# A change to a kernel

A Trainium2 kernel in raw Bass. Each change is traced through the code before it is run; then its result is given, and at the end why.

## The inputs

From the reference program:

~~~python
D_MODEL = 1024
BATCH = 1
SEQ = 1024
DEPTH = 1
DEC_BATCH = 1
DEC_SEQ = 64
PAST_LEN = 2048
CHUNK = 64
Q_BLOCK = 128
A_HEADS = 8
NOPE_DIM = 64
ROPE_DIM = 32
V_DIM = 64
Q_LORA = 384
KV_LORA = 256
ROPE_THETA = 10000.0
SM_SCALE = (NOPE_DIM + ROPE_DIM) ** -0.5
R_HEADS = 8
R_HEAD_DIM = 64
R_WIDTH = R_HEADS * R_HEAD_DIM
DECAY_LORA = 64
AAA_LORA = 64
GATE_LORA = 128
RW_COLS = 3 * R_WIDTH + DECAY_LORA + AAA_LORA + GATE_LORA
MLA_COLS = Q_LORA + KV_LORA + ROPE_DIM
IN_COLS = MLA_COLS + RW_COLS
D_MIX = A_HEADS * V_DIM + R_WIDTH
D_FF = -(-8 * D_MODEL // (3 * 256)) * 256
RMS_EPS = 1e-6
LNX_EPS = 64e-5
kernel_name = 'hybrid_mla_rwkv7_stream_step'
~~~

The reference program's inputs, by name, type and shape:

~~~text
x_prompt: float32 [1, 1024, 1024]
x_sample: float32 [1, 64, 1024]
c_prompt: float32 [1, 1024]
c_sample: float32 [1, 1024]
cache_ckv: float32 [1, 1, 2048, 256]
cache_krope: float32 [1, 1, 2048, 32]
state_wkv: float32 [1, 1, 8, 64, 64]
state_shift: float32 [1, 1, 1792]
ada_w: float32 [1, 1024, 6144]
ada_b: float32 [1, 6144]
norm_g: float32 [1, 4, 1024]
w_in: float32 [1, 1024, 2464]
q_norm_g: float32 [1, 384]
kv_norm_g: float32 [1, 256]
w_uq: float32 [1, 384, 768]
w_uk: float32 [1, 256, 8, 64]
w_uv: float32 [1, 256, 8, 64]
rw_mu: float32 [1, 1792]
rw_w0: float32 [1, 512]
rw_w2: float32 [1, 64, 512]
rw_a0: float32 [1, 512]
rw_a2: float32 [1, 64, 512]
rw_g2: float32 [1, 128, 512]
rw_kk: float32 [1, 512]
rw_ka: float32 [1, 512]
rw_rk: float32 [1, 8, 64]
lnx_g: float32 [1, 512]
lnx_b: float32 [1, 512]
w_out: float32 [1, 1024, 1024]
w_gate: float32 [1, 1024, 2816]
w_up: float32 [1, 1024, 2816]
w_down: float32 [1, 2816, 1024]
~~~

## The kernel

This version passes the check below. Parts that the changes do not touch are left out, as marked.

~~~python
from contextlib import ExitStack, contextmanager
import numpy as np
import concourse.bass as bass
from concourse import mybir
F32 = mybir.dt.float32
F32R = mybir.dt.float32r
ALU = mybir.AluOpType
ACT = mybir.ActivationFunctionType
AX_X = mybir.AxisListType.X
P = 128
D = 1024
KD = D // P
TP = 1024
TS = 64
T = TP + TS
PAST = 2048
C = 64
HEADS = 8
PAIRS = HEADS // 2
DH = 64
ROPE = 32
QL, KVL = 384, 256
KQ, KKV = QL // P, KVL // P
RW = 512
KR = RW // P
# ... lines 26 to 29 left out
TM = T + 1
SAMPLE_COL = TP + 1
KEYS = T + PAST
SCALE = (DH + ROPE) ** -0.5
DECAY = float(np.exp(-0.5))
NEG = -1e30
CH = [(0, 364), (364, 364), (728, 360)]
CM = 363
LEVELS = 6
SF = 6
CHUNKS = TP // C
K_IDENT, K_ONES, K_BLOCK, K_GMASK, K_LEVEL, K_EYE2 = 0, 128, 256, 384, 512, 512 + LEVELS * 64
K_EPS = K_EYE2 + 64
K_CS = K_EPS + 4
K_ALL = K_CS + T
V_NORM, V_QG, V_KVG, V_MU, V_W0, V_A0, V_KK, V_KA, V_RK, V_LG, V_LB = 0, 32, 35, 37, 51, 55, 59, 63, 67, 71, 75
V_ADAB, V_C, V_SHIFT = 79, 127, 143
# ... lines 47 to 77 stand in the diff
WB = 6
class Steps:
    def __init__(self, eng, sem):
        self.eng, self.sem, self.base, self.n = eng, sem, 0, 0
    def mark(self, ins):
        ins.then_inc(self.sem, 1)
        self.n += 1
    def wait(self):
        self.eng.wait_ge(self.sem, self.base + self.n)
    def done(self, ins):
        self.mark(ins)
        self.wait()
    @contextmanager
    def loop(self, count, per):
        start = self.base + self.n
        count = count if isinstance(count, range) else range(count)
        with self.eng.Fori(count[0], count[-1] + 1) as i:
            self.base, self.n = (i * per + (start - count[0] * per) if per else start), 0
            yield i
            assert self.n == per, f"the body makes {self.n} steps, not {per}"
        self.base, self.n = start + len(count) * per, 0
def build(nc, d):
    with ExitStack() as ctx:
        def sem(name):
            return ctx.enter_context(nc.semaphore(name))
        def place(start, *tensors):
            out = []
            for name, shape, *dt in tensors:
                out.append(nc.alloc_sbuf_tensor_at(name, shape, dt[0] if dt else F32, offset=start))
                start += -(-int(np.prod(shape[1:])) * 4 // 32) * 32
            return *out, start
        (con, vec, mod, gains, cs_c, omm, oma, sh_out, sm, krope, rstd, WA) = place(
            17 * 1024,
# ... lines 111 to 117 stand in the diff
            WA, ("wraw0", tile), ("wraw1", tile), ("whi0", tile, F32R), ("whi1", tile, F32R), ("wlo0", tile, F32R), ("wlo1", tile, F32R))
        wraw, whi, wlo = [wraw0, wraw1], [whi0, whi1], [wlo0, wlo1]
        hhi, hlo, R2 = place(R1, ("hhi", [P, KD, T], F32R), ("hlo", [P, KD, T], F32R))
        END = nc.sbuf_usable_end
        sq = [P, 4, 364]
        x1, s0, s1, r0, r1, end = place(R2, ("x1", [P, KD, T]), ("sq1_0", sq), ("sq1_1", sq), ("mrow0", [P, P]), ("mrow1", [P, P]))
        sq1, mrow = [s0, s1], [r0, r1]
        assert end <= END
        *slab, end = place(R1, *((f"slab{u}", [P, KD, 512]) for u in range(EARLY)))
        assert end <= R2
        cq, ckv, raw0, raw1, mix, end = place(R2, ("cq", [P, KQ, T]), ("ckv", [P, KKV, T]), ("raw0", [P, TM + 1]), ("raw1", [P, TM + 1]),
# ... lines 129 to 131 left out
        RAW_AT = R2 + (KQ + KKV) * T * 4
        MIX_AT = RAW_AT + 2 * (-(-(TM + 1) * 4 // 32) * 32)
        lw, kk, bb, sqr, rn, w2a2, g2, end = place(R1, ("lw", [P, KR, TM]), ("kk", [P, KR, TM]), ("bb", [P, KR, TM]), ("sqr", [P, TM]),
                                                   ("rn", [P, TM]), ("w2a2", [P, RW]), ("g2", [P, RW]))
        assert end <= R2
        sl0, sl1, end = place(WA, ("sq_lat0", sq), ("sq_lat1", sq))
        sq_lat = [sl0, sl1]
        bn0, bn1, go0, go1, tmp, end = place(WA, ("bn0", [P, TM]), ("bn1", [P, TM]), ("go0", [P, TM]), ("go1", [P, TM]), ("tmp", [P, TM]))
        bonus, gout = [bn0, bn1], [go0, go1]
        assert end <= R1
        cum, pinc0, pneg, bk, ar0, vv, gm0, tt0, xt, bktm0, uv, st0, st1, rhs, end = place(
# ... lines 143 to 148 left out
        assert end <= R1
        gm1, end = place(WA - T * 4, ("gm1", [P, 2, PAIRS, 2 * C]))
        assert end <= WA
        nlev, tt1, end = place(RAW_AT, ("nlev", [P, LEVELS, PAIRS, C]), ("tt1", [P, 2, PAIRS, C]))
        assert end <= MIX_AT
        past, kt0, kt1, qt0, qt1, vt, aw, pinc1, end = place(
            R1, ("past", [P, KKV, PAST]), ("kt0", [P, KEYS]), ("kt1", [P, KEYS]), ("qt0", [P, T]), ("qt1", [P, T]), ("vt", [P, 25, P]), ("aw", [P, 1280]),
# ... lines 156 to 167 stand in the diff
        yt, _ = place(R2, ("yt", [P, KR, T]))
        bon, gat, end = place(MIX_AT, ("bon", [P, KR, T]), ("gat", [P, KR, T]))
        assert end <= OATT_AT
        yn, ysq0, ysq1, LATE_AT = place(R1, ("yn", [P, KR, T]), ("ysq0", [P, T]), ("ysq1", [P, T]))
        ysq = [ysq0, ysq1]
        l0, l1, r0, r1, end = place(LATE_AT, ("late0", [P, KD, 512]), ("late1", [P, KD, 512]), ("mrow2", [P, P]), ("mrow3", [P, P]))
        late, late_row = [l0, l1], [r0, r1]
        assert end <= R2
        m1, x2, s0, s1, end = place(R2, ("m1", [P, KD, T]), ("x2", [P, KD, T]), ("sq2_0", sq), ("sq2_1", sq))
        sq2 = [s0, s1]
        assert end <= END
        acc, ahi, alo, draw, dhi0, dhi1, dlo0, dlo1, sil0, sil1, sil2, end = place(
# ... lines 180 to 184 left out
        x3, _ = place(R1, ("x3", [P, KD, T]))
        s0, s1, end = place(R1 + KD * T * 4, ("sq3_0", sq), ("sq3_1", sq))
        assert end <= R2
        sq3 = [s0, s1]
        ps = ctx.enter_context(nc.psum_tensor("ps", [P, 8, 512], F32))
        ident = con[:, K_IDENT:K_IDENT + P]
# ... lines 191 to 197 left out
        cs = con[:, K_CS:K_CS + T]
# ... lines 199 to 237 left out
        past_in, aw_in = sem("past_in"), sem("aw_in")
        krope_put = sem("krope_put")
        ka_ev, kd_ev, kp_mm = sem("k_even_evicted"), sem("k_odd_evicted"), sem("k_mm")
# ... lines 241 to 246 stand in the diff
        acc_zero = sem("acc_zero")
# ... lines 248 to 264 left out
        def load_weight(eng, m, u, first=False):
# ... lines 266 to 268 left out
        def split_hi(act, m, u, first=False):
# ... lines 270 to 290 left out
        for r, (name, (k, _)) in enumerate(NORMS.items()):
# ... lines 292 to 317 left out
        def norm_root(act, name, c):
# ... lines 319 to 326 left out
            nc.scalar.activation(rstd[:, a:a + n], ps[:, 6 + q % 2, 0:n], ACT.Sqrt, bias=eps_rms, scale=1.0 / width).then_inc(root_ready, 1)
        def norm_recip(dve, name, c):
            a, n = CH[c]
            q = chunk_no[name] + c
# ... lines 331 to 336 stand in the diff
        def slots(emit, numbers, first=0):
            return (unit for x in numbers for unit in emit(first + x, x % 2))
        def slot_units(numbers):
            return sum(SLOT_UNITS if x < SLOTS - 1 else LAST_SLOT_UNITS for x in numbers)
        def over_tiles(ap2, k):
            return ap2.unsqueeze(1).broadcast_to([P, k, ap2.shape[1]])
        def interleave(one, costs, other, steps_other):
            done, work = 0, 0
            for cost in costs:
                next(one)
                work += cost
                while done * sum(costs) < work * steps_other:
                    next(other)
                    done += 1
            assert next(one, None) is None and next(other, None) is None
        FIRST_SLOTS, MID_SLOTS, LAST_SLOTS = range(0, 5), range(1, 5), range(SLOTS - 5, SLOTS)
        block = ctx.enter_context(nc.Block())
        @block.sync
        def _(sp):
            for u in range(2):
                sp.sem_inc(y_sent[u], 16)
            sp.dma_start(con[:, :], d["table"]).then_inc(const_in, 16)
# ... lines 359 to 418 left out
            for e in range(2):
                sp.dma_start(kt[e][64:96, T:KEYS], d["krope_t"]).then_inc(past_in, 16)
            sp.dma_start(state[1][:, :, :].rearrange("p a b -> p (a b)"), d["state0"]).then_inc(state_in, 16)
            def store_y(i, u):
                sp.wait_ge(c_yev, i + 1 + 1)
                sp.dma_start(d["y_chunks"][i, :, :], ybuf[u][:, :, :].rearrange("p a b -> p (a b)")).then_inc(y_sent[u], 16)
            def slot_moves(s, x, hp, aw_at):
                if x == aw_at:
                    sp.wait_ge(vp_mm, 7 * hp + 7)
                    sp.dma_start(aw[:, :], d["att_w"][hp + 1, :, :]).then_inc(aw_in, 16)
# ... lines 429 to 435 left out
            with sp.Fori(1, PAIRS - 1) as hp:
                for x in MID_SLOTS:
                    slot_moves(4 * hp + x, x, hp, 2)
            for x in LAST_SLOTS[:-1]:
                slot_moves(x, x, PAIRS - 1, None)
            sp.wait_ge(c_sev, CHUNKS + 1)
            sp.dma_start(d["wkv"][0, :, :], state[0][:, :, :].rearrange("p a b -> p (a b)")).then_inc(state_out, 16)
# ... lines 443 to 449 stand in the diff
                sp.wait_ge(y_sent[u], 16 * (CHUNKS // 2 + 1 - u) + 16)
# ... lines 451 to 507 left out
        def _(pool):
# ... lines 509 to 523 left out
            def prepare(f, u):
# ... lines 525 to 527 left out
                for e in range(2):
                    r = slice(64 * e, 64 * e + 64)
                    k_half = bk[r, :, C * (1 - e):C * (1 - e) + C]
                    nc.gpsimd.tensor_tensor(k_half, cin[u][r, 4, :, :], pneg[r, :, :], ALU.mult).then_inc(c_k, 1)
            def slot_pool(s, u):
                if not isinstance(s, int) or s <= CHUNKS:
                    pool.wait_ge(c_gm, 2 * s + 2 + 1)
                    pool.wait_ge(c_xmm, LEVELS * s + 1)
                    for l in range(LEVELS):
                        for e in range(2):
                            r = slice(64 * e, 64 * e + 64)
                            lv = con[r, K_LEVEL + C * l:K_LEVEL + C * l + C].unsqueeze(1).broadcast_to([64, PAIRS, C])
                            nc.gpsimd.tensor_tensor(nlev[r, l, :, :], gm[u][r, e, :, 0:C], lv, ALU.mult).then_inc(c_lev, 1)
# ... lines 541 to 550 left out
            with pool.Fori(0, CHUNKS // 2 - 1) as s2:
                for x in (1, 2):
# ... lines 553 to 559 stand in the diff
            pool.wait_ge(lo_ready, 6)
            nc.gpsimd.memset(acc[:, :, :], 0.0).then_inc(acc_zero, 1)
        @block.scalar
        def _(act):
# ... lines 564 to 638 left out
                def place(c):
                    a, n = CH[c]
                    if c < 2:
                        return [(raw[u][:, 1 + a:1 + a + n], 0, n)]
                    return [(raw[u][:, 1 + a:1 + TP], 0, TP - a), (raw[u][:, TM + 1 - TS:TM + 1], TP - a, TS)]
# ... lines 644 to 726 left out
            def slot_scalar(s, u):
# ... lines 728 to 743 left out
                nc.scalar.copy(vz[u][64:128, :, 0:64], v3[64:128, :, 0:64]).then_inc(c_tm, 1)
# ... lines 745 to 763 left out
                for l in range(4, LEVELS):
# ... lines 765 to 819 stand in the diff
                    act.wait_ge(var_mm, j - 1)
# ... lines 821 to 839 left out
            for j in range(KR):
                act.wait_ge(y_norm, j + 1)
                nc.scalar.activation(yt[:, j, :], yt[:, j, :], ACT.Identity, bias=vec[:, V_LB + j:V_LB + j + 1],
# ... lines 843 to 849 stand in the diff
                nc.scalar.copy(dst, src).then_inc(osplit_hi, 1)
# ... lines 851 to 866 left out
            def down_hi(g, u):
                act.wait_ge(d_in, 16 * (2 * g + u + 1))
                act.wait_ge(down_ready, 24 * g + 1)
                nc.scalar.copy(dhi[u][:, :], draw[:, :]).then_inc(d_hi, 1)
# ... lines 871 to 918 left out
        def _(dve):
# ... lines 920 to 944 left out
            def gain(which, at0, plus, last=False):
                g = vec[:, V_NORM + 8 * which:V_NORM + 8 * which + 8].unsqueeze(2).broadcast_to([P, 8, 2])
                ins = nc.vector.scalar_tensor_tensor(out=gains[:, which, :, :], in0=mod[:, at0:at0 + 8, :], scalar=plus, in1=g,
# ... lines 948 to 1064 left out
            def slot_vector(s, u):
# ... lines 1066 to 1095 left out
                for l in range(4, LEVELS):
                    invert_level(s, u, l)
# ... lines 1098 to 1164 stand in the diff
                    dve.wait_ge(mean_mm, 3 * j + c + 1)
                    ins = nc.vector.scalar_tensor_tensor(out=yt[:, j, a:a + n], in0=ps[:, c, 0:n], scalar=-1.0 / DH, in1=yt[:, j, a:a + n],
                                                         op0=ALU.mult, op1=ALU.add)
                    if c < 2:
                        step.mark(ins)
# ... lines 1170 to 1172 left out
            for j in range(KR):
# ... lines 1174 to 1176 left out
                nc.vector.tensor_tensor(yt[:, j, :], yt[:, j, :], yn[:, j, :], ALU.mult).then_inc(y_norm, 1)
            dve.wait_ge(bg_back, 32)
            for j in range(KR):
                dve.wait_ge(y_affine, j + 1)
                step.done(nc.vector.tensor_tensor(yt[:, j, :], yt[:, j, :], bon[:, j, :], ALU.add))
                nc.vector.tensor_tensor(yt[:, j, :], yt[:, j, :], gat[:, j, :], ALU.mult).then_inc(rw_done, 1)
            dve.wait_ge(mod_done, SLABS)
# ... lines 1184 to 1190 stand in the diff
                hi = o_parts(hhi)[i][0].bitcast(F32)
                nc.vector.tensor_tensor(dst, src, hi, ALU.subtract).then_inc(osplit_lo, 1)
# ... lines 1193 to 1196 left out
            def residual(dst, src, which, c, signal):
                parts = [(k, b, w, s) for k in range(KD) for b, w, s in segments(c)]
                for i, (k, b, w, s) in enumerate(parts):
                    ins = nc.vector.scalar_tensor_tensor(out=dst[:, k, b:b + w], in0=src[:, k, b:b + w], scalar=gains[:, which, k, s:s + 1],
# ... lines 1201 to 1290 left out
        def _(pe):
            def before_small():
                pe.sem_inc(waited, 1)
# ... lines 1294 to 1465 left out
                    yield
# ... lines 1467 to 1579 stand in the diff
                    if j:
# ... lines 1581 to 1740 left out
    y, ckv, krope = (got[f"out_{n}"].T for n in ("y", "ckv_out", "krope_out"))
# ... lines 1742 to 1746 left out
~~~

## The check

Each version is built for the chip and then run in the instruction-level simulator with its race detector on. The run must end, and the outputs must be finite and agree with the reference within bounds. A version can fail by a data race, a semaphore race, a deadlock, NaN or inf, wrong values, a read of memory that it has not written, or a refusal by the build. The simulator fills memory that was never written with NaN and refuses most reads of bytes that still belong to an earlier tile.

## Change 1, to the kernel above

~~~diff
--- before.py
+++ after.py
@@ -47,31 +47,61 @@
 V_ALL = 157
 K_CHUNKS = CH + [(T + 512 * j, 512) for j in range(PAST // 512)]
 V_GROUPS = [[0, 1, 2, 3], [4, 5, 6, 7], [8]] + [list(range(9 + 4 * j, 13 + 4 * j)) for j in range(4)]
-PJOBS = 2 * (TP // P)
-JOBS = PJOBS + 2
-QTILES = JOBS // 2
-T_PLAN = [[(a, min(a + 4, jb // 2 + 1)) for a in range(0, jb // 2 + 1, 4)] for jb in range(PJOBS)] + 2 * [[(0, 8), (8, 16), (16, 17)]]
-T_FIRST = [sum(len(x) for x in T_PLAN[:jb]) for jb in range(JOBS + 1)]
-T_GROUPS = T_FIRST[-1]
-def job_units():
-    units = [("scores", 0, 0), ("scores", 1, 0)]
-    for jb in range(JOBS):
-        if jb == PJOBS:
-            units.append(("scores", jb, 0))
-        units += [("turn", jb, g) for g in range(len(T_PLAN[jb]))]
-        if jb + 2 < PJOBS:
-            units.append(("scores", jb + 2, 0))
-        if jb == PJOBS:
-            units.append(("scores", jb + 1, 0))
-        units.append(("values", jb, 0))
-    return units
-JOB_UNITS = job_units()
-def unit_cost(kind, jb, g):
-    tiles = jb // 2 + 1 if jb < PJOBS else 17
-    t0, t1 = T_PLAN[jb][g]
-    return {"scores": P * tiles, "turn": P * (t1 - t0) // 2, "values": P * tiles if jb < PJOBS else TS * tiles}[kind]
-ATT_COSTS = ([KKV * n for _, n in K_CHUNKS] + 2 * [KQ * n for _, n in CH]
-             + [KKV * P * len(t) for t in V_GROUPS] + [unit_cost(*u) for u in JOB_UNITS])
+PROMPT_JOBS = [x for i in range(TP // C // 2) for x in (TP // C - 1 - i, i)]
+SAMPLE_JOB, SAMPLE_PARTS, SAMPLE_AT = TP // C, 4, 6
+SKEYS = TS + PAST
+SPART = SKEYS // SAMPLE_PARTS
+JOB_ORDER = PROMPT_JOBS[:SAMPLE_AT] + [SAMPLE_JOB] + PROMPT_JOBS[SAMPLE_AT:]
+JOBS = len(JOB_ORDER)
+def job_groups(job):
+    n, most = (job // 2 + 1, 4) if job < SAMPLE_JOB else (1 + PAST // P, 3)
+    parts = -(-n // most)
+    return [(n * i // parts, n * (i + 1) // parts) for i in range(parts)]
+TURNS = [(job, t0, t1) for job in JOB_ORDER for t0, t1 in job_groups(job)]
+T_END = {job: i + 1 for i, (job, _, _) in enumerate(TURNS)}
+SCORES = [(job, 0) for job in PROMPT_JOBS[:2]]
+for at, next_job in enumerate(PROMPT_JOBS[2:]):
+    SCORES += [(next_job, 0)] + [(SAMPLE_JOB, at)] * (at < SAMPLE_PARTS)
+S_END = {job: i + 1 for i, (job, _) in enumerate(SCORES)}
+P_END = {job: i + 1 + (SAMPLE_PARTS - 1) * (i >= SAMPLE_AT) for i, job in enumerate(JOB_ORDER)}
+N_SCORES, N_TURNS, N_NORMS, RING = len(SCORES), len(TURNS), P_END[JOB_ORDER[-1]], 3
+assert N_SCORES % 2 == 0 and N_TURNS % RING == 0
+def pair_units(first, last):
+    units = [("keys", l, 0) for l in range(len(K_CHUNKS)) if first]
+    units += [("query", l, 0) for l in range(2 * len(CH))] + [("value", g, 0) for g in range(len(V_GROUPS))]
+    next_keys = [("keys", l, 1) for l in range(len(K_CHUNKS)) if not last]
+    scored, out, before = 0, None, None
+    def scores(count):
+        nonlocal scored
+        new = range(scored, min(scored + count, N_SCORES))
+        scored += len(new)
+        units.extend(("scores", x, 0) for x in new)
+        if not new and next_keys:
+            units.append(next_keys.pop(0))
+        return [("exp", x, 0) for x in new]
+    units += scores(2) + [("norm", JOB_ORDER[0], 0)]
+    for i, job in enumerate(JOB_ORDER):
+        groups = [x for x, turn in enumerate(TURNS) if turn[0] == job]
+        for x in groups:
+            units.append(("turn", x, 0))
+            if out is not None:
+                units.append(("out", out, 0))
+                out = None
+            if x == groups[0]:
+                if i + 1 < JOBS:
+                    units.append(("norm", JOB_ORDER[i + 1], 0))
+                exps = [] if job == SAMPLE_JOB else scores(2 if i < SAMPLE_PARTS else 1)
+            if x == groups[-1]:
+                units += exps
+            if before is not None:
+                units.append(("values", before, 0))
+                if TURNS[before][0] != job:
+                    out = TURNS[before][0]
+            before = x
+    return units + [("values", before, 0), ("out", JOB_ORDER[-1], 0)] + next_keys
+FIRST_UNITS, MID_UNITS, LAST_UNITS = pair_units(True, False), pair_units(False, False), pair_units(False, True)
+def unit_counts(units):
+    return [int(kind not in ("exp", "norm", "out")) for kind, _, _ in units]
 SLOTS = TP // C + 2
 SLOT_UNITS, LAST_SLOT_UNITS = 2 + 1 + 2 * (LEVELS - 1), 4
 EARLY, SLABS = 4, 12
@@ -111,7 +141,7 @@
             ("con", [P, K_ALL]), ("vec", [P, V_ALL]), ("mod", [P, 48, 2]),
             ("gains", [P, 4, 8, 2]),
             ("cs_c", [P, 8, 2]), ("omm", [P, 14]), ("oma", [P, 4]),
-            ("sh_out", [P, 14, 2]), ("sm", [P, 3, 2]),
+            ("sh_out", [P, 14, 2]), ("sm", [P, 32]),
             ("krope", [P, T]), ("rstd", [P, T]))
         tile = [P, KD, P]
         wraw0, wraw1, whi0, whi1, wlo0, wlo1, R1 = place(
@@ -156,12 +186,12 @@
             ("pinc1", [P, PAIRS, C + 1]))
         kt, qt = [kt0, kt1], [qt0, qt1]
         assert end <= R2
-        ci0, ci1, yb0, yb1, vz0, vz1, ar1, bktm1, pr0, pr1, pt0, pt1, rt0, rt1, end = place(
+        ci0, ci1, yb0, yb1, vz0, vz1, ar1, bktm1, pr0, pr1, spr, pt, rt0, rt1, end = place(
             MIX_AT, ("ci0", [P, SF, PAIRS, C]), ("ci1", [P, SF, PAIRS, C]), ("yb0", [P, PAIRS, C]), ("yb1", [P, PAIRS, C]),
             ("vz0", [P, PAIRS, P]), ("vz1", [P, PAIRS, P]), ("ar1", [P, PAIRS, 2 * C]), ("bktm1", [P, PAIRS, P]),
-            ("pr0", [P, TS + PAST]), ("pr1", [P, TS + PAST]), ("pt0", [P, 1088]), ("pt1", [P, 1088]), ("rt0", [P, 364]), ("rt1", [P, 364]))
+            ("pr0", [P, TP]), ("pr1", [P, TP]), ("spr", [P, SKEYS]), ("pt", [P, RING, 4 * P]), ("rt0", [P, 364]), ("rt1", [P, 364]))
         pinc, ar, gm, tt, bktm, vz = [pinc0, pinc1], [ar0, ar1], [gm0, gm1], [tt0, tt1], [bktm0, bktm1], [vz0, vz1]
-        cin, ybuf, probs, pt, rtmp = [ci0, ci1], [yb0, yb1], [pr0, pr1], [pt0, pt1], [rt0, rt1]
+        cin, ybuf, probs, rtmp = [ci0, ci1], [yb0, yb1], [pr0, pr1], [rt0, rt1]
         OATT_AT = (END - PAIRS * T * 4) // 32 * 32
         assert end <= OATT_AT
         oatt, _ = place(OATT_AT, ("oatt", [P, PAIRS, T]))
@@ -241,6 +271,7 @@
         qp_mm, qa_ev, qd_ev = sem("q_mm"), sem("q_nope_evicted"), sem("q_rope_evicted")
         vp_mm, v_ev = sem("v_mm"), sem("v_evicted")
         s_mm, nmax, p_exp, p_norm = sem("scores_ready"), sem("negmax_ready"), sem("exp_ready"), sem("probs_ready")
+        smp_max, smp_scale = sem("sample_negmax_ready"), sem("sample_scale_ready")
         t_mm, t_ev, o_mm, o_ev = sem("probs_t_ready"), sem("probs_t_evicted"), sem("out_heads_ready"), sem("out_evicted")
         osplit_hi, osplit_lo = sem("osplit_hi"), sem("osplit_lo")
         x2_in, x2_done, x2_out = sem("x2_in"), sem("x2_done"), sem("x2_out")
@@ -331,6 +362,21 @@
             dve.wait_ge(root_ready, q + 1)
             nc.vector.reciprocal(rstd[:, a:a + n], rstd[:, a:a + n]).then_inc(rstd_ready, 1)
             dve.wait_ge(rstd_ready, q + 1)
+        def probs_of(job):
+            return spr if job == SAMPLE_JOB else probs[PROMPT_JOBS.index(job) % 2]
+        def tile_rows(job, t):
+            if job == SAMPLE_JOB:
+                return 8 + t, TS + P * (t - 1) if t else 0, P if t else TS
+            return t, P * t, min(P, C * (job + 1) - P * t)
+        def score_pieces(x):
+            job, part = SCORES[x]
+            at, n, step_n = (TP + SPART * part, SPART, SPART // 2) if job == SAMPLE_JOB else (0, C * (job + 1), 512)
+            return [(b, at + s, min(step_n, n - s)) for b, s in enumerate(range(0, n, step_n))]
+        def score_cols(x):
+            job, _ = SCORES[x]
+            banks = ps[:, 2 * (x % 2):2 * (x % 2) + 2, :]
+            return banks[:, :, 0:SPART // 2] if job == SAMPLE_JOB else banks.rearrange("p a b -> p (a b)")[:, 0:C * (job + 1)]
+        NMAX, SUM, RECIP, S_NMAX, S_SUM, S_SCALE, S_ALL, S_TOTAL, S_RECIP = 0, 2, 4, 8, 12, 16, 20, 21, 22
         def at_least(eng, signal, value):
             if not isinstance(value, int) or value > 0:
                 eng.wait_ge(signal, value)
@@ -443,7 +489,7 @@
             store_y(CHUNKS, 0)
             sp.wait_ge(c_sev, CHUNKS + 1 + 1)
             sp.dma_start(d["wkv"][1, :, :], state[1][:, :, :].rearrange("p a b -> p (a b)")).then_inc(state_out, 16)
-            sp.wait_ge(o_ev, QTILES * PAIRS + 1)
+            sp.wait_ge(o_ev, JOBS * PAIRS + 1)
             load_slab = lambda n: sp.dma_start(late[n % 2][:, :, :], ada[:, :, 512 * n:512 * n + 512]).then_inc(late_in[n % 2], 16)
             load_slab(EARLY)
             for u in range(2):
@@ -553,7 +599,7 @@
                     slot_pool(2 * s2 + x, x % 2)
             for x in range(CHUNKS - 1, SLOTS):
                 slot_pool(x, x % 2)
-            pool.wait_ge(o_ev, QTILES * PAIRS + 1)
+            pool.wait_ge(o_ev, JOBS * PAIRS + 1)
             for u in range(2):
                 nc.gpsimd.memset(late_row[u][:, :], 0.0).then_inc(mrow_zero, 1)
             pool.wait_ge(hi_ready, 12)
@@ -765,55 +811,61 @@
                     level_copy(s, l)
                     yield
                     yield
-            def attend_scalar(hp):
-                for l, (dst, n) in enumerate(K_CHUNKS):
-                    act.wait_ge(kp_mm, 7 * hp + l + 1)
-                    nc.scalar.copy(kt[0][0:64, dst:dst + n], ps[0:64, l % 4, 0:n]).then_inc(ka_ev, 1)
-                    yield
-                for e in range(2):
-                    for c, (a, n) in enumerate(CH):
-                        l = 3 * e + c
-                        act.wait_ge(qp_mm, 6 * hp + l + 1)
-                        nc.scalar.mul(qt[e][0:64, a:a + n], ps[0:64, 4 + l % 2, 0:n], SCALE).then_inc(qa_ev, 1)
-                        yield
-                for g, tiles in enumerate(V_GROUPS):
-                    act.wait_ge(vp_mm, 7 * hp + g + 1)
-                    rows = TS if tiles == [8] else P
-                    nc.scalar.copy(vt[0:rows, tiles[0]:tiles[-1] + 1, :],
-                                   ps[0:rows, (7 + g) % 4, 0:P * len(tiles)].rearrange("p (a b) -> p a b", b=P)).then_inc(v_ev, 1)
-                    yield
-                for kind, jb, g in JOB_UNITS:
-                    if kind == "scores":
-                        exponentials(jb, hp)
-                    if kind == "turn":
-                        put_probs(jb, g, hp)
-                    yield
-            def exponentials(jb, hp):
-                u = jb % 2
-                act.wait_ge(nmax, JOBS * hp + jb + 1)
-                act.wait_ge(t_mm, T_GROUPS * hp + (T_FIRST[jb - 1] if jb >= 2 else 0) + 1)
-                if jb < PJOBS:
-                    n = P * (jb // 2 + 1)
-                    dst, src, r = probs[u][:, 0:n], ps[:, 2 * u:2 * u + 2, :].rearrange("p a b -> p (a b)")[:, 0:n], slice(0, P)
+            def attend_scalar(hp, units):
+                for kind, x, ahead in units:
+                    if kind == "keys":
+                        put_keys(x, hp + ahead)
+                    elif kind == "query":
+                        put_query(x, hp)
+                    elif kind == "value":
+                        put_value(x, hp)
+                    elif kind == "exp":
+                        exponentials(x, hp)
+                    elif kind == "turn":
+                        put_probs(x, hp)
+                    yield
+            def put_keys(l, hp):
+                dst, n = K_CHUNKS[l]
+                act.wait_ge(kp_mm, 7 * hp + l + 1)
+                nc.scalar.copy(kt[0][0:64, dst:dst + n], ps[0:64, l % 4, 0:n]).then_inc(ka_ev, 1)
+            def put_query(l, hp):
+                e, (a, n) = l // 3, CH[l % 3]
+                act.wait_ge(qp_mm, 6 * hp + l + 1)
+                nc.scalar.mul(qt[e][0:64, a:a + n], ps[0:64, 4 + l % 2, 0:n], SCALE).then_inc(qa_ev, 1)
+            def put_value(g, hp):
+                tiles = V_GROUPS[g]
+                act.wait_ge(vp_mm, 7 * hp + g + 1)
+                rows = TS if tiles == [8] else P
+                nc.scalar.copy(vt[0:rows, tiles[0]:tiles[-1] + 1, :],
+                               ps[0:rows, (7 + g) % 4, 0:P * len(tiles)].rearrange("p (a b) -> p a b", b=P)).then_inc(v_ev, 1)
+            def exponentials(x, hp):
+                job, part = SCORES[x]
+                act.wait_ge(nmax, N_SCORES * hp + x + 1)
+                if job == SAMPLE_JOB:
+                    act.wait_ge(t_mm, N_TURNS * hp + 1)
+                    dst, at = spr[:, SPART * part:SPART * part + SPART].rearrange("p (a b) -> p a b", a=2), part
+                    stats = (S_NMAX + part, S_SUM + part)
                 else:
-                    dst, src, r = probs[u][0:TS, :].rearrange("p (a b) -> p a b", a=6), ps[0:TS, 0:6, 0:352], slice(0, TS)
-                nc.scalar.activation(dst, src, ACT.Exp, bias=sm[r, 0, u:u + 1], accum_out=sm[r, 1, u:u + 1]).then_inc(p_exp, 1)
-            def put_probs(jb, g, hp):
-                u = jb % 2
-                t0, t1 = T_PLAN[jb][g]
-                act.wait_ge(o_mm, JOBS * hp + max(jb - 1, 0) + 1)
-                act.wait_ge(t_mm, T_GROUPS * hp + T_FIRST[jb] + g + 1 + 1)
-                w = P if jb < PJOBS else TS
-                if jb >= PJOBS and g == 0:
-                    step.mark(nc.scalar.copy(pt[u][0:TS, 0:w], ps[0:TS, 4, 0:w]))
-                    nc.scalar.copy(pt[u][:, w:t1 * w], ps[:, 4, w:t1 * w]).then_inc(t_ev, 1)
-                else:
-                    nc.scalar.copy(pt[u][:, t0 * w:t1 * w], ps[:, 4, 0:(t1 - t0) * w]).then_inc(t_ev, 1)
+                    u = PROMPT_JOBS.index(job) % 2
+                    before = PROMPT_JOBS.index(job) - 2
+                    act.wait_ge(t_mm, N_TURNS * hp + (T_END[PROMPT_JOBS[before]] if before >= 0 else 0) + 1)
+                    dst, stats = probs[u][:, 0:C * (job + 1)], (NMAX + u, SUM + u)
+                nc.scalar.activation(dst, score_cols(x), ACT.Exp, bias=sm[:, stats[0]:stats[0] + 1],
+                                     accum_out=sm[:, stats[1]:stats[1] + 1]).then_inc(p_exp, 1)
+                if job == SAMPLE_JOB and part == SAMPLE_PARTS - 1:
+                    act.wait_ge(smp_max, hp + 1)
+                    nc.scalar.activation(sm[:, S_SCALE:S_SCALE + SAMPLE_PARTS], sm[:, S_NMAX:S_NMAX + SAMPLE_PARTS], ACT.Exp,
+                                         bias=sm[:, S_ALL:S_ALL + 1], scale=-1.0).then_inc(smp_scale, 1)
+            def put_probs(x, hp):
+                _, t0, t1 = TURNS[x]
+                at_least(act, o_mm, N_TURNS * hp + x - RING + 1 + 1)
+                act.wait_ge(t_mm, N_TURNS * hp + x + 1 + 1)
+                nc.scalar.copy(pt[:, x % RING, 0:P * (t1 - t0)], ps[:, 4, 0:P * (t1 - t0)]).then_inc(t_ev, 1)
             prepare_scalar(0, 0)
-            interleave(attend_scalar(0), ATT_COSTS, slots(slot_scalar, FIRST_SLOTS), slot_units(FIRST_SLOTS))
-            with step.loop(range(1, PAIRS - 1), 2 + 4 * 3) as hp:
-                interleave(attend_scalar(hp), ATT_COSTS, slots(slot_scalar, MID_SLOTS, 4 * hp), slot_units(MID_SLOTS))
-            interleave(attend_scalar(PAIRS - 1), ATT_COSTS, slots(slot_scalar, LAST_SLOTS), slot_units(LAST_SLOTS))
+            interleave(attend_scalar(0, FIRST_UNITS), unit_counts(FIRST_UNITS), slots(slot_scalar, FIRST_SLOTS), slot_units(FIRST_SLOTS))
+            with step.loop(range(1, PAIRS - 1), 4 * 3) as hp:
+                interleave(attend_scalar(hp, MID_UNITS), unit_counts(MID_UNITS), slots(slot_scalar, MID_SLOTS, 4 * hp), slot_units(MID_SLOTS))
+            interleave(attend_scalar(PAIRS - 1, LAST_UNITS), unit_counts(LAST_UNITS), slots(slot_scalar, LAST_SLOTS), slot_units(LAST_SLOTS))
             def y_squares(j):
                 act.wait_ge(yc_done, j + 1)
                 if j >= 2:
@@ -843,7 +895,7 @@
                                      scale=vec[:, V_LG + j:V_LG + j + 1]).then_inc(y_affine, 1)
             split_hi(act, OUT_M, 0)
             split_hi(act, OUT_M, 1)
-            act.wait_ge(o_ev, QTILES * PAIRS + 1)
+            act.wait_ge(o_ev, JOBS * PAIRS + 1)
             act.wait_ge(rw_done, KR)
             act.wait_ge(mod_done, SLABS)
             for dst, src in o_parts(hhi):
@@ -1098,67 +1150,74 @@
                     yield
                     if l < LEVELS - 1:
                         yield
-            def job_max(jb, hp):
-                u = jb % 2
-                dve.wait_ge(s_mm, JOBS * hp + jb + 1)
-                if jb < PJOBS:
-                    n = P * (jb // 2 + 1)
-                    scores = ps[:, 2 * u:2 * u + 2, :].rearrange("p a b -> p (a b)")
-                    step.done(nc.vector.memset(scores[0:C, n - C:n], NEG))
-                    nc.vector.tensor_reduce(sm[:, 0, u:u + 1], scores[:, 0:n], AX_X, ALU.max, negate=True).then_inc(nmax, 1)
+            def job_max(x, hp):
+                job, part = SCORES[x]
+                dve.wait_ge(s_mm, N_SCORES * hp + x + 1)
+                if job == SAMPLE_JOB:
+                    nc.vector.tensor_reduce(sm[:, S_NMAX + part:S_NMAX + part + 1], score_cols(x), mybir.AxisListType.XY, ALU.max,
+                                            negate=True).then_inc(nmax, 1)
+                    if part == SAMPLE_PARTS - 1:
+                        dve.wait_ge(nmax, N_SCORES * hp + x + 1)
+                        nc.vector.tensor_reduce(sm[:, S_ALL:S_ALL + 1], sm[:, S_NMAX:S_NMAX + SAMPLE_PARTS], AX_X, ALU.min).then_inc(smp_max, 1)
                 else:
-                    nc.vector.tensor_reduce(sm[0:TS, 0, u:u + 1], ps[0:TS, 0:6, 0:352], mybir.AxisListType.XY, ALU.max, negate=True).then_inc(nmax, 1)
-            def job_norm(jb, hp):
-                u = jb % 2
-                r = slice(0, P if jb < PJOBS else TS)
-                n = P * (jb // 2 + 1) if jb < PJOBS else TS + PAST
-                dve.wait_ge(p_exp, JOBS * hp + jb + 1)
-                step.done(nc.vector.reciprocal(sm[r, 2, u:u + 1], sm[r, 1, u:u + 1]))
-                nc.vector.tensor_scalar(probs[u][r, 0:n], probs[u][r, 0:n], sm[r, 2, u:u + 1], None, ALU.mult).then_inc(p_norm, 1)
-            def put_out(i, hp):
-                a, w = (P * i, P) if i < QTILES - 1 else (TP, TS)
-                dve.wait_ge(o_mm, JOBS * hp + 2 * i + 2 + 1)
-                nc.vector.tensor_copy(oatt[:, bass.ds(hp, 1), a:a + w].rearrange("p a b -> p (a b)"), ps[:, 5, 0:w]).then_inc(o_ev, 1)
-            def attend_vector(hp):
-                for l, (dst, n) in enumerate(K_CHUNKS):
-                    dve.wait_ge(kp_mm, 7 * hp + l + 1)
-                    nc.vector.tensor_copy(kt[1][0:64, dst:dst + n], ps[64:128, l % 4, 0:n]).then_inc(kd_ev, 1)
-                    yield
-                for e in range(2):
-                    for c, (a, n) in enumerate(CH):
-                        l = 3 * e + c
-                        dve.wait_ge(qp_mm, 6 * hp + l + 1)
-                        dve.wait_ge(qd_ev, 6 * hp + l + 1)
-                        step.mark(nc.vector.scalar_tensor_tensor(out=rtmp[0][64:96, 0:n], in0=ps[64:96, 4 + l % 2, 0:n], scalar=SCALE,
-                                                                 in1=cs[64:96, a:a + n], op0=ALU.mult, op1=ALU.mult))
-                        step.done(nc.vector.scalar_tensor_tensor(out=rtmp[1][64:96, 0:n], in0=ps[96:128, 4 + l % 2, 0:n], scalar=SCALE,
-                                                                 in1=cs[96:128, a:a + n], op0=ALU.mult, op1=ALU.mult))
-                        nc.vector.tensor_tensor(qt[e][64:96, a:a + n], rtmp[0][64:96, 0:n], rtmp[1][64:96, 0:n], ALU.add).then_inc(qd_ev, 1)
-                        yield
-                for g in V_GROUPS:
-                    yield
-                pending = []
-                for kind, jb, g in JOB_UNITS:
-                    if kind == "scores":
-                        for x in pending:
-                            job_norm(x, hp)
-                        pending = [jb]
-                        job_max(jb, hp)
-                    else:
-                        for x in pending:
-                            job_norm(x, hp)
-                        pending = []
-                    if kind == "values" and jb % 2:
-                        put_out(jb // 2, hp)
+                    u = PROMPT_JOBS.index(job) % 2
+                    nc.vector.tensor_reduce(sm[:, NMAX + u:NMAX + u + 1], score_cols(x), AX_X, ALU.max, negate=True).then_inc(nmax, 1)
+            def job_norm(job, hp):
+                dve.wait_ge(p_exp, N_SCORES * hp + S_END[job])
+                if job == SAMPLE_JOB:
+                    scale = sm[:, S_SCALE:S_SCALE + SAMPLE_PARTS]
+                    sums = sm[:, S_SUM:S_SUM + SAMPLE_PARTS]
+                    dve.wait_ge(smp_scale, hp + 1)
+                    step.done(nc.vector.tensor_tensor(sums, sums, scale, ALU.mult))
+                    step.done(nc.vector.tensor_reduce(sm[:, S_TOTAL:S_TOTAL + 1], sums, AX_X, ALU.add))
+                    step.done(nc.vector.reciprocal(sm[:, S_RECIP:S_RECIP + 1], sm[:, S_TOTAL:S_TOTAL + 1]))
+                    step.done(nc.vector.tensor_scalar(scale, scale, sm[:, S_RECIP:S_RECIP + 1], None, ALU.mult))
+                    for part in range(SAMPLE_PARTS):
+                        keys = spr[:, SPART * part:SPART * part + SPART]
+                        nc.vector.tensor_scalar(keys, keys, sm[:, S_SCALE + part:S_SCALE + part + 1], None, ALU.mult).then_inc(p_norm, 1)
+                else:
+                    u = PROMPT_JOBS.index(job) % 2
+                    recip, keys = sm[:, RECIP + u:RECIP + u + 1], probs[u][:, 0:C * (job + 1)]
+                    step.done(nc.vector.reciprocal(recip, sm[:, SUM + u:SUM + u + 1]))
+                    nc.vector.tensor_scalar(keys, keys, recip, None, ALU.mult).then_inc(p_norm, 1)
+            def put_out(job, hp):
+                a = C * job
+                dve.wait_ge(o_mm, N_TURNS * hp + T_END[job] + 1)
+                nc.vector.tensor_copy(oatt[:, bass.ds(hp, 1), a:a + C].rearrange("p a b -> p (a b)"), ps[:, 5, 0:C]).then_inc(o_ev, 1)
+            def put_keys(l, hp):
+                dst, n = K_CHUNKS[l]
+                dve.wait_ge(kp_mm, 7 * hp + l + 1)
+                nc.vector.tensor_copy(kt[1][0:64, dst:dst + n], ps[64:128, l % 4, 0:n]).then_inc(kd_ev, 1)
+            def put_query(l, hp):
+                e, (a, n) = l // 3, CH[l % 3]
+                dve.wait_ge(qp_mm, 6 * hp + l + 1)
+                dve.wait_ge(qd_ev, 6 * hp + l + 1)
+                step.mark(nc.vector.scalar_tensor_tensor(out=rtmp[0][64:96, 0:n], in0=ps[64:96, 4 + l % 2, 0:n], scalar=SCALE,
+                                                         in1=cs[64:96, a:a + n], op0=ALU.mult, op1=ALU.mult))
+                step.done(nc.vector.scalar_tensor_tensor(out=rtmp[1][64:96, 0:n], in0=ps[96:128, 4 + l % 2, 0:n], scalar=SCALE,
+                                                         in1=cs[96:128, a:a + n], op0=ALU.mult, op1=ALU.mult))
+                nc.vector.tensor_tensor(qt[e][64:96, a:a + n], rtmp[0][64:96, 0:n], rtmp[1][64:96, 0:n], ALU.add).then_inc(qd_ev, 1)
+            def attend_vector(hp, units):
+                for kind, x, ahead in units:
+                    if kind == "keys":
+                        put_keys(x, hp + ahead)
+                    elif kind == "query":
+                        put_query(x, hp)
+                    elif kind == "scores":
+                        job_max(x, hp)
+                    elif kind == "norm":
+                        job_norm(x, hp)
+                    elif kind == "out":
+                        put_out(x, hp)
                     yield
             dve.wait_ge(state_ready, 4)
             prepare_sums(0, 0)
             prepare_rows(0, 0)
-            interleave(attend_vector(0), ATT_COSTS, slots(slot_vector, FIRST_SLOTS), slot_units(FIRST_SLOTS))
-            with step.loop(range(1, PAIRS - 1), 12 + PJOBS + JOBS + 4 * 8) as hp:
-                interleave(attend_vector(hp), ATT_COSTS, slots(slot_vector, MID_SLOTS, 4 * hp), slot_units(MID_SLOTS))
+            interleave(attend_vector(0, FIRST_UNITS), unit_counts(FIRST_UNITS), slots(slot_vector, FIRST_SLOTS), slot_units(FIRST_SLOTS))
+            with step.loop(range(1, PAIRS - 1), 12 + len(PROMPT_JOBS) + 4 + 4 * 8) as hp:
+                interleave(attend_vector(hp, MID_UNITS), unit_counts(MID_UNITS), slots(slot_vector, MID_SLOTS, 4 * hp), slot_units(MID_SLOTS))
             dve.wait_ge(state_in, 16)
-            interleave(attend_vector(PAIRS - 1), ATT_COSTS, slots(slot_vector, LAST_SLOTS), slot_units(LAST_SLOTS))
+            interleave(attend_vector(PAIRS - 1, LAST_UNITS), unit_counts(LAST_UNITS), slots(slot_vector, LAST_SLOTS), slot_units(LAST_SLOTS))
             dve.wait_ge(y_back, 16 * KR)
             for j in range(KR):
                 for c, (a, n) in enumerate(CH):
@@ -1184,7 +1243,7 @@
             gain(1, 16, 0.0)
             gain(2, 32, 1.0)
             gain(3, 40, 0.0)
-            dve.wait_ge(o_ev, QTILES * PAIRS + 1)
+            dve.wait_ge(o_ev, JOBS * PAIRS + 1)
             dve.wait_ge(rw_done, KR)
             for i, (dst, src) in enumerate(o_parts(hlo)):
                 dve.wait_ge(osplit_hi, i + 1)
@@ -1467,113 +1526,107 @@
             pe.wait_ge(qkv_norm, 6)
             pe.wait_ge(past_in, 48)
             pe.wait_ge(krope_copied, 2)
-            def scores(jb, hp):
-                e, u, i = jb % 2, jb % 2, jb // 2
-                if jb >= PJOBS:
-                    pe.wait_ge(p_exp, JOBS * hp + jb)
-                    pe.wait_ge(t_ev, T_GROUPS * hp + T_FIRST[jb])
-                    pe.wait_ge(o_ev, QTILES * hp + QTILES - 1 + 1)
-                    for b in range(6):
-                        mm = nc.tensor.matmul(ps[0:TS, b, 0:352], qt[e][0:96, TP:T], kt[e][0:96, TP + 352 * b:TP + 352 * b + 352], start=True, stop=True)
+            def scores(x, hp):
+                job, _ = SCORES[x]
+                q0 = TP if job == SAMPLE_JOB else C * job
+                if x >= 2:
+                    pe.wait_ge(p_exp, N_SCORES * hp + x - 1)
                 else:
-                    if jb >= 2:
-                        pe.wait_ge(p_exp, JOBS * hp + jb - 1)
-                    n = P * (i + 1)
-                    for b, n0 in enumerate(range(0, n, 512)):
-                        w = min(512, n - n0)
-                        mm = nc.tensor.matmul(ps[:, 2 * u + b, 0:w], qt[e][0:96, P * i:P * i + P], kt[e][0:96, n0:n0 + w], start=True, stop=True)
+                    pe.wait_ge(v_ev, 7 * hp + 7)
+                    pe.wait_ge(kd_ev, 7 * hp + 7)
+                    pe.wait_ge(qa_ev, 6 * hp + 6)
+                    pe.wait_ge(qd_ev, 6 * hp + 6 + 1)
+                before_small()
+                for b, k0, n in score_pieces(x):
+                    for e in range(2):
+                        mm = nc.tensor.matmul(ps[64 * e:64 * e + 64, 2 * (x % 2) + b, 0:n], qt[e][0:96, q0:q0 + C], kt[e][0:96, k0:k0 + n],
+                                              start=True, stop=True)
                 mm.then_inc(s_mm, 1)
-            def turn(jb, g, hp):
-                u = jb % 2
-                pe.wait_ge(p_norm, JOBS * hp + jb + 1)
-                t0, t1 = T_PLAN[jb][g]
-                tg = T_FIRST[jb] + g
-                if tg >= 1:
-                    pe.wait_ge(t_ev, T_GROUPS * hp + tg)
-                if jb >= PJOBS:
-                    before_small()
+            def turn(x, hp):
+                job, t0, t1 = TURNS[x]
+                pe.wait_ge(p_norm, N_NORMS * hp + P_END[job])
+                at_least(pe, t_ev, N_TURNS * hp + x)
+                before_small()
                 for t in range(t0, t1):
-                    if jb < PJOBS:
-                        mm = nc.tensor.transpose(ps[:, 4, P * (t - t0):P * (t - t0) + P], probs[u][:, P * t:P * t + P], ident)
-                    else:
-                        k0, rows = (0, TS) if t == 0 else (TS + P * (t - 1), P)
-                        mm = nc.tensor.transpose(ps[0:rows, 4, TS * (t - t0):TS * (t - t0) + TS], probs[u][0:TS, k0:k0 + rows], con[0:TS, 0:TS])
+                    _, k0, rows = tile_rows(job, t)
+                    mm = nc.tensor.transpose(ps[0:rows, 4, P * (t - t0):P * (t - t0) + P], probs_of(job)[:, k0:k0 + rows], ident)
                 mm.then_inc(t_mm, 1)
-            def values(jb, hp):
-                e, u, i = jb % 2, jb % 2, jb // 2
-                pe.wait_ge(t_ev, T_GROUPS * hp + T_FIRST[jb + 1])
-                if i >= 1:
-                    pe.wait_ge(o_ev, QTILES * hp + i + 1)
-                r = slice(64 * e, 64 * e + 64)
-                if jb == PJOBS:
-                    pe.wait_ge(p_exp, JOBS * hp + JOBS)
-                if jb >= PJOBS:
-                    before_small()
-                    for t in range(17):
-                        rows = slice(0, TS if t == 0 else P)
-                        mm = nc.tensor.matmul(ps[r, 5, 0:TS], vt[rows, 8 + t, r], pt[u][rows, TS * t:TS * t + TS], start=(t == 0), stop=(t == 16))
+            def values(x, hp):
+                job, t0, t1 = TURNS[x]
+                n = job_groups(job)[-1][1]
+                pe.wait_ge(t_ev, N_TURNS * hp + x + 1)
+                if t0 == 0:
+                    pe.wait_ge(o_ev, JOBS * hp + JOB_ORDER.index(job) + 1)
+                before_small()
+                for t in range(t0, t1):
+                    at, _, rows = tile_rows(job, t)
+                    for e in range(2):
+                        r = slice(64 * e, 64 * e + 64)
+                        mm = nc.tensor.matmul(ps[r, 5, 0:C], vt[0:rows, at, r], pt[0:rows, x % RING, P * (t - t0) + 64 * e:P * (t - t0) + 64 * e + 64],
+                                              start=(t == 0), stop=(t == n - 1))
+                mm.then_inc(o_mm, 1)
+            def keys(l, hp):
+                dst, n = K_CHUNKS[l]
+                if l == 0:
+                    pe.wait_ge(aw_in, 16 * hp + 16)
+                    at_least(pe, p_exp, N_SCORES * hp)
+                if l >= 4:
+                    pe.wait_ge(ka_ev, 7 * hp + l - 3)
+                    pe.wait_ge(kd_ev, 7 * hp + l - 3)
+                for k in range(KKV):
+                    src = ckv[:, k, dst:dst + n] if l < 3 else past[:, k, dst - T:dst - T + n]
+                    mm = nc.tensor.matmul(ps[:, l % 4, 0:n], aw[:, 768 + P * k:768 + P * k + P], src, start=(k == 0), stop=(k == KKV - 1))
+                mm.then_inc(kp_mm, 1)
+            def query(l, hp):
+                e, (a, n) = l // 3, CH[l % 3]
+                if l == 0:
+                    at_least(pe, t_ev, N_TURNS * hp)
+                elif l == 1:
+                    pe.wait_ge(o_ev, JOBS * hp + 1)
                 else:
-                    for t in range(i + 1):
-                        mm = nc.tensor.matmul(ps[r, 5, 0:P], vt[:, t, r], pt[u][:, P * t:P * t + P], start=(t == 0), stop=(t == i))
-                mm.then_inc(o_mm, 1)
-            def attend_tensor(hp):
-                pe.wait_ge(aw_in, 16 * hp + 16)
-                pe.wait_ge(o_ev, QTILES * hp + 1)
-                wq = lambda e, k: aw[:, 384 * e + P * k:384 * e + P * k + P]
-                wk = lambda k: aw[:, 768 + P * k:768 + P * k + P]
-                wv = lambda k: aw[:, 1024 + P * k:1024 + P * k + P]
-                for l, (dst, n) in enumerate(K_CHUNKS):
-                    if l >= 4:
-                        pe.wait_ge(ka_ev, 7 * hp + l - 3)
-                        pe.wait_ge(kd_ev, 7 * hp + l - 3)
+                    pe.wait_ge(qa_ev, 6 * hp + l - 1)
+                    pe.wait_ge(qd_ev, 6 * hp + l - 1 + 1)
+                for k in range(KQ):
+                    mm = nc.tensor.matmul(ps[:, 4 + l % 2, 0:n], aw[:, 384 * e + P * k:384 * e + P * k + P], cq[:, k, a:a + n],
+                                          start=(k == 0), stop=(k == KQ - 1))
+                mm.then_inc(qp_mm, 1)
+            def value(g, hp):
+                tiles = V_GROUPS[g]
+                if g + 3 < 7:
+                    pe.wait_ge(ka_ev, 7 * hp + g + 4)
+                    pe.wait_ge(kd_ev, 7 * hp + g + 4)
+                else:
+                    pe.wait_ge(v_ev, 7 * hp + g - 3)
+                for x, t in enumerate(tiles):
+                    rows = TS if t == 8 else P
                     for k in range(KKV):
-                        src = ckv[:, k, dst:dst + n] if l < 3 else past[:, k, dst - T:dst - T + n]
-                        mm = nc.tensor.matmul(ps[:, l % 4, 0:n], wk(k), src, start=(k == 0), stop=(k == KKV - 1))
-                    mm.then_inc(kp_mm, 1)
-                    yield
-                for e in range(2):
-                    for c, (a, n) in enumerate(CH):
-                        l = 3 * e + c
-                        if l >= 2:
-                            pe.wait_ge(qa_ev, 6 * hp + l - 1)
-                            pe.wait_ge(qd_ev, 6 * hp + l - 1 + 1)
-                        for k in range(KQ):
-                            mm = nc.tensor.matmul(ps[:, 4 + l % 2, 0:n], wq(e, k), cq[:, k, a:a + n], start=(k == 0), stop=(k == KQ - 1))
-                        mm.then_inc(qp_mm, 1)
-                        yield
-                for g, tiles in enumerate(V_GROUPS):
-                    if g + 3 < 7:
-                        pe.wait_ge(ka_ev, 7 * hp + g + 4)
-                        pe.wait_ge(kd_ev, 7 * hp + g + 4)
-                    else:
-                        pe.wait_ge(v_ev, 7 * hp + g - 3)
-                    for x, t in enumerate(tiles):
-                        rows = TS if t == 8 else P
-                        for k in range(KKV):
-                            src = ckv[:, k, P * t:P * t + rows] if t < 9 else past[:, k, P * (t - 9):P * (t - 9) + P]
-                            mm = nc.tensor.matmul(ps[0:rows, (7 + g) % 4, P * x:P * x + P], src, wv(k), start=(k == 0), stop=(k == KKV - 1))
-                    mm.then_inc(vp_mm, 1)
-                    yield
-                pe.wait_ge(v_ev, 7 * hp + 7)
-                pe.wait_ge(kd_ev, 7 * hp + 7)
-                pe.wait_ge(qa_ev, 6 * hp + 6)
-                pe.wait_ge(qd_ev, 6 * hp + 6 + 1)
-                for kind, jb, g in JOB_UNITS:
-                    if kind == "scores":
-                        scores(jb, hp)
+                        src = ckv[:, k, P * t:P * t + rows] if t < 9 else past[:, k, P * (t - 9):P * (t - 9) + P]
+                        mm = nc.tensor.matmul(ps[0:rows, (7 + g) % 4, P * x:P * x + P], src, aw[:, 1024 + P * k:1024 + P * k + P],
+                                              start=(k == 0), stop=(k == KKV - 1))
+                mm.then_inc(vp_mm, 1)
+            def attend_tensor(hp, units):
+                for kind, x, ahead in units:
+                    if kind == "keys":
+                        keys(x, hp + ahead)
+                    elif kind == "query":
+                        query(x, hp)
+                    elif kind == "value":
+                        value(x, hp)
+                    elif kind == "scores":
+                        scores(x, hp)
                     elif kind == "turn":
-                        turn(jb, g, hp)
-                    else:
-                        values(jb, hp)
+                        turn(x, hp)
+                    elif kind == "values":
+                        values(x, hp)
                     yield
             pe.wait_ge(state_ready, 4)
-            interleave(attend_tensor(0), ATT_COSTS, slots(slot_tensor, FIRST_SLOTS), slot_units(FIRST_SLOTS))
+            interleave(attend_tensor(0, FIRST_UNITS), unit_counts(FIRST_UNITS), slots(slot_tensor, FIRST_SLOTS), slot_units(FIRST_SLOTS))
             with pe.Fori(1, PAIRS - 1) as hp:
-                interleave(attend_tensor(hp), ATT_COSTS, slots(slot_tensor, MID_SLOTS, 4 * hp), slot_units(MID_SLOTS))
+                interleave(attend_tensor(hp, MID_UNITS), unit_counts(MID_UNITS), slots(slot_tensor, MID_SLOTS, 4 * hp), slot_units(MID_SLOTS))
             pe.wait_ge(state_in, 16)
-            interleave(attend_tensor(PAIRS - 1), ATT_COSTS, slots(slot_tensor, LAST_SLOTS), slot_units(LAST_SLOTS))
+            interleave(attend_tensor(PAIRS - 1, LAST_UNITS), unit_counts(LAST_UNITS), slots(slot_tensor, LAST_SLOTS), slot_units(LAST_SLOTS))
             pe.wait_ge(y_back, 16 * KR)
-            pe.wait_ge(o_ev, QTILES * PAIRS + 1)
+            pe.wait_ge(o_ev, JOBS * PAIRS + 1)
             pe.wait_ge(c_yev, CHUNKS + 1 + 1)
             for j in range(KR):
                 for c, (a, n) in enumerate(CH):
~~~

### Trace

1. Hunks in order.
 - Plan tables: 16 prompt jobs of 64 queries with both heads on 128 partitions, one sample job in four score parts, and `pair_units`, which lists units for PE, ACT and DVE.
 - `sm` grows to 32 columns. `pr0/pr1` shrink to TP, and `spr` and the three-slot `pt` replace the old `pt0/pt1`.
 - New semaphores `smp_max` and `smp_scale`, and helpers for tiles and score pieces.
 - SP, Pool, ACT, DVE and PE waits on `o_ev` change from QTILES to JOBS.
 - ACT: `exponentials`, `put_probs`, `put_keys` and others, with step count 4*3.
 - DVE: `job_max`, `job_norm`, `put_out`, with step count 12+16+4+32.
 - PE: scores in banks 0-3, turns in bank 4, values in bank 5, keys of the next pair issued ahead.

2. Constants. PROMPT_JOBS is 15,0,14,1,13,2,12,3,11,4,10,5,9,6,8,7. JOB_ORDER puts the sample (job 16) at index 6, so JOBS = 17. Jobs 0-7 have one group each, jobs 8-15 two, and the sample ceil(17/3) = 6. N_TURNS = 8+16+6 = 30, a multiple of 3. SCORES has 2+14+4 = 20 entries. N_NORMS = 17+3 = 20, and the increments of `p_norm` are 16+4 = 20. The asserts hold.

3. Space. The old probability buffers took 2*2112+2*1088 = 6400 words. The new ones take 2*1024+2112+1536 = 5696, so the region at MIX_AT shrinks by 2816 bytes. `sm` goes from 32 padded bytes to 128, which shifts `WA` and the region starts that follow from it by 96 bytes. The total against END cannot be formed from the printed lines, and the growth is small.

4. Are the new score matmuls legal? `ps[64 * e:64 * e + 64, 2 * (x % 2) + b, 0:n]` has n at most 512 for a prompt job and 264 for the sample (528 in two pieces), each inside one bank. The two heads use separate quadrants. The PSUM page of the Trainium skill clears written bits per bank and quadrant, so `start=True` on head 1 leaves head 0 alone. The same closes the interleaved accumulation groups in `values`: partitions 0-63 and 64-127 of bank 5.

5. Does the 128-partition copy in `put_probs` read unwritten PSUM when a tile has 64 rows? Turn 0 is job 15, tiles 0-3, all 128 rows, so it writes all 512 columns of bank 4 first. Later short tiles leave stale finite words above, and `values` reads `pt[0:rows, ...]` only. Nothing wrong follows.

6. Sample softmax. `S_NMAX` holds minus the part maxima and `S_ALL` their minimum, which is minus the overall maximum. `scale=-1.0` with bias `S_ALL` gives exp(max_part - max_all). The sums are scaled, added and inverted, and each step is closed by `step.done`. `job_norm` waits for `p_exp` at S_END[16] = 10 and for `smp_scale`. The arithmetic is right.

7. Does `exponentials` overwrite probabilities too early? Score 2 is job 14 in buffer 0. ACT waits `t_mm` ≥ 30hp + T_END[15] + 1 = 30hp+3, that is turns 0 and 1 done over a base of one. For `spr` the wait is 30hp+1, meaning the previous pair's turns. From score 2 on, banks are guarded by `p_exp` ≥ 20hp + x - 1 before score x. Ordered.

8. `pt` ring: `put_probs(x)` waits `o_mm` ≥ 30hp + x - 1. With base one, turn 3 needs value 2, i.e. values(0) done. PE issues values(0) right after turn 1, so the wait can be met.

9. Next the unit list, by hand. Start: scores 0, 1, exp 0, 1, norm 15.
 - i=0: turn 0, norm 0, scores 2, 3, then turn 1, exp 2, 3, values 0.
 - i=1 (job 0): turn 2, norm 14, scores 4, 5, exp 4, 5, values 1, and here `out = TURNS[before][0]` = 15.
 - i=2 (job 14): turn 3, then `("out", 15, 0)`, norm 1, scores, values 2, `out` becomes 0; turn 4 emits out 0.

 So the out unit of a job is only remembered when its last values unit is appended, and is appended after the next turn.

10. Middle: turns of the sample are at i=6. Its first turn appends the values of job 2's last group and remembers out 2, and its second turn emits that. Scores are exhausted after i=14 (2+8+2+8 = 20). At i=15 and i=16 two `keys` units of the next pair are taken instead. Their banks 0 and 1 are free because `at_least(eng=pe, p_exp, N_SCORES*hp)` with hp+1 covers all 20 exponentials.

11. The end is the place to test: is every job's out emitted? JOB_ORDER ends 6, 8, 7. Job 6 is turn 26, job 8 has n = 5 and so turns 27 and 28, and job 7 has n = 4 and so turn 29 alone.
 - i=15: turn 27, values 26, out remembered = 6. Turn 28 emits out 6, sets None, and appends values 27; TURNS[27] is also job 8, so nothing is remembered.
 - i=16: turn 29; `out` is None, so nothing is emitted. Then values 28 is appended, TURNS[28][0] = 8 differs from 7, and `out` = 8. The loop ends.
 - The return is `units + [("values", before, 0), ("out", JOB_ORDER[-1], 0)] + next_keys`: values 29 and out 7. No line appends ("out", 8, 0).

12. Does anything wait for it? `values(29)`: t0 is 0, so PE executes `pe.wait_ge(o_ev, JOBS * hp + JOB_ORDER.index(job) + 1)` with index(7) = 16: for hp = 0 the value is 17. `o_ev` is incremented by `put_out` once per out unit. Before out 7, the outs in the list are those of indices 0-14, fifteen of them; the base of one (seen in the old `QTILES * hp + 1` at hp = 0, its setter left out) makes 16. So 16 < 17.

13. Could DVE add the missing one? Its next out unit is job 7, and `put_out(7)` waits `o_mm` ≥ 30 + 1, which needs values 29 to have run on PE. PE waits for DVE and DVE for PE. Neither `interleave` nor `unit_counts` notices: costs and yields have equal length, since both walk the same list. The DVE step count has no out marks (12+16+4+32 agrees), so no builder assertion fires. The final `JOBS * PAIRS + 1` = 69 waits could not be met either.

14. Could something fail before this in the first pair? `query` 0 and 1 guard banks 4 and 5 by `t_ev` and `o_ev`. `value` guards banks by `ka_ev`, `kd_ev` and `v_ev`. DVE reads of scores precede ACT's through `nmax`. `put_out` reads bank 5 after `o_mm`, and the next job's first values unit waits `o_ev`. No unordered pair appears, and values before that point are finite.

15. Weighing: the missing out unit of job 8 is certain on every schedule, in the first head pair, at values(29). Nothing met earlier fails; the 96-byte shift is only a small build risk. The forecast is that PE stops for ever at `o_ev` ≥ 17 while DVE waits on `o_mm`: a deadlock.

Verdict before the run: it deadlocks (chance of passing: 4 in 100).

### Result

The version deadlocked.

~~~text
DeadlockException: Deadlock detected!
simulate(): machine quiescent with 9 timeline(s) still parked — deadlock:
  Core 0: DVE waits for PE, PE waits for DVE.
  The program has branches, so an instruction said to be still to come may never run.
  Core 0: DVE is stuck at I-4065 (TensorCopy, kernel.py:1186): out_heads_ready (Sem224) is 30 and must be >= 31. PE I-8524 (Matmult, kernel.py:1565) would add 1, but comes 8 instructions after I-8516, where PE is stuck; 60 more instructions would add to it.
  Core 0: PE is stuck at I-8516 (EventSemaphore, just before kernel.py:1565): out_evicted (Sem225) is 16 and must be >= 17. DVE I-4065 (TensorCopy, kernel.py:1186) would add 1, but DVE is stuck at it; 32 more instructions would add to it.
  Core 0: SP is stuck at I-15332 (FusedRegOps, just before kernel.py:454): c_ab (Sem174) is 6 and must be >= 7. DVE I-4265 (TensorTensor, kernel.py:1089) would add 1, but comes 98 instructions after I-4065, where DVE is stuck; 6 more instructions would add to it.
  Core 0: ACT is stuck at I-1651 (TensorCopy, kernel.py:830): k_mm (Sem210) is 9 and must be >= 10. PE I-8526 (Matmult, kernel.py:1578) would add 1, but comes 10 instructions after I-8516, where PE is stuck; 11 more instructions would add to it.
  Core 0: PL is stuck at I-15359 (FusedRegOps, just before kernel.py:586): c_gm
~~~

## Trying a fix

Steps 11 to 13 found it: `pair_units` never appends job 8's out unit. DVE's wait at 30 of 31 is `put_out` of job 7; PE's wait at 16 of 17 is `values(29)`. The return line must emit the remembered `out` before that last values unit.

~~~diff
--- before.py
+++ after.py
@@ -99,5 +99,5 @@
                     out = TURNS[before][0]
             before = x
-    return units + [("values", before, 0), ("out", JOB_ORDER[-1], 0)] + next_keys
+    return units + [("out", out, 0), ("values", before, 0), ("out", JOB_ORDER[-1], 0)] + next_keys
 FIRST_UNITS, MID_UNITS, LAST_UNITS = pair_units(True, False), pair_units(False, False), pair_units(False, True)
 def unit_counts(units):
~~~

`put_out(8)` waits for `o_mm` at 30, the value reached in the message, and lifts `o_ev` to 17, which frees `values(29)` and then job 7. Each pair now makes 17 outs, so 69 is met. The new unit has cost 0 and makes no step marks, so the interleaving and loop counts hold. Untested are the keys issued ahead, the loop pairs and the later reuse of the probability space; recounting their printed waits shows no second fault. Chance of passing: 83 in 100.

The patched version passed the check.

The pass confirms the cure: the run ends and its outputs agree, though the patched version was not run on a chip. The patch supplies the lost copy; the only wait it adds is that of `put_out(8)` itself, for `o_mm` at 30 in the first pair, and the wait of `values(29)` stays as it was, so no part of the change is given up. The forecast calls the keys issued ahead untested; the failed run had already multiplied two of the second pair's chunks. Emitting `out` after the loop, before the return, would do as well.

## Why change 1 failed

A wait can be met only if the increments it counts are issued at places that do not themselves wait for what stands behind it. The rule comes from the semaphore arithmetic of `values` and `put_out`. Before the change, `put_out` followed every odd values job in the same trip, so nothing was left pending at the end of the list. A chip would hang too: the Trainium skill's page "Debugging Trainium Hangs" lists unsatisfiable semaphore waits as a cause (not run).

The trace in hindsight. Steps 11 to 13 decided it, and they hold. The base of one in step 12 rested on a left-out setter; the message's counts settle it for `o_ev` and `o_mm`. Step 3's space total could not be formed; the program was built, so the space suffices. Steps 4 to 8 and 14 closed their doubts by reading; the patched version's pass bears them out in the simulator only. Step 10's two early key units agree with ACT stopping at the third. The trace named no second fault, and none appeared.

To carry over. When a unit list delays an action to the next loop trip, run the last trips by hand, including items with different group counts, and check that what is still pending is flushed before the wait that counts it.
